# A change to a kernel

A Trainium2 kernel in Tile. Each change is traced through the code before it is run; then its result is given, and at the end why.

## The inputs

From the reference program:

~~~python
D_MODEL = 1024
BATCH = 1
SEQ = 1024
DEPTH = 1
CTX_LEN = 256
GRID_W = 64
N_HEADS = 16
N_KV_HEADS = 4
GROUP = N_HEADS // N_KV_HEADS
HEAD_DIM = D_MODEL // N_HEADS
ATTN_WIDTH = N_HEADS * HEAD_DIM
KV_WIDTH = N_KV_HEADS * HEAD_DIM
WINDOW = 128
Q_BLOCK = 128
ROPE_BASE = 10000.0
CONV_WIDTH = D_MODEL
CONV_SIZE = 3
N_EXPERTS = 16
EXPERT_FF = D_MODEL
CAPACITY_FACTOR = 2
N_MOD = 6
IN_WIDTH = ATTN_WIDTH + 2 * KV_WIDTH + 3 * CONV_WIDTH + 2 * D_MODEL
EPS = 1e-6
NEG_INF = -1e30
kernel_name = "hybrid_gated_swa_shortconv_ecmoe_dit"
_drawn_inputs = setup_inputs
def setup_inputs(seed: int = 0) -> dict:
    key = jax.random.key(seed)
    ks = jax.random.split(key, 20)
    f32 = jnp.float32
    def nrm(k, shape, scale):
        return jax.random.normal(k, shape, f32) * scale
    return {
        'x': nrm(ks[0], (BATCH, SEQ, D_MODEL), 1.0),
        'c': nrm(ks[1], (BATCH, D_MODEL), 1.0),
        'ctx': nrm(ks[2], (BATCH, CTX_LEN, D_MODEL), 1.0),
        'c_ctx': nrm(ks[3], (D_MODEL,), 1.0),
        'w_mod': nrm(ks[4], (DEPTH, D_MODEL, N_MOD * D_MODEL), 0.5 * D_MODEL ** -0.5),
        'b_mod': nrm(ks[5], (DEPTH, N_MOD * D_MODEL), 0.02),
        'norm1_g': 1.0 + nrm(ks[6], (DEPTH, D_MODEL), 0.02),
        'w_in': nrm(ks[7], (DEPTH, D_MODEL, IN_WIDTH), D_MODEL ** -0.5),
        'attn_sink': nrm(ks[8], (DEPTH, N_KV_HEADS, GROUP), 0.5),
        'conv_w': nrm(ks[9], (DEPTH, CONV_SIZE, CONV_WIDTH), CONV_SIZE ** -0.5),
        'w_proj_attn': nrm(ks[10], (DEPTH, ATTN_WIDTH, D_MODEL), ATTN_WIDTH ** -0.5),
        'w_proj_conv': nrm(ks[11], (DEPTH, CONV_WIDTH, D_MODEL), CONV_WIDTH ** -0.5),
        'w_out': nrm(ks[12], (DEPTH, D_MODEL, D_MODEL), D_MODEL ** -0.5),
        'norm2_g': 1.0 + nrm(ks[13], (DEPTH, D_MODEL), 0.02),
        'w_router': nrm(ks[14], (DEPTH, D_MODEL, N_EXPERTS), D_MODEL ** -0.5),
        'w_exp_gate': nrm(ks[15], (DEPTH, N_EXPERTS, D_MODEL, EXPERT_FF), D_MODEL ** -0.5),
        'w_exp_up': nrm(ks[16], (DEPTH, N_EXPERTS, D_MODEL, EXPERT_FF), D_MODEL ** -0.5),
        'w_exp_down': nrm(ks[17], (DEPTH, N_EXPERTS, EXPERT_FF, D_MODEL), EXPERT_FF ** -0.5),
        'final_norm_g': 1.0 + nrm(ks[18], (D_MODEL,), 0.02),
    }
def setup_inputs(seed=0):
    import zlib
    import numpy as np
    out = dict(_drawn_inputs(seed))
    spreads = {}
    factors = {'ctx': 15.206,
     'b_mod': 2.909,
     'norm1_g': 6.835,
     'attn_sink': 8.0,
     'norm2_g': 43.393,
     'final_norm_g': 8.52,
     'c_ctx': 4.507}
    for name, (base, spread) in spreads.items():
        noise = np.random.default_rng([zlib.crc32(name.encode()), seed]).standard_normal(out[name].shape)
        drawn = base * np.exp(spread * noise) if base else spread * noise
        out[name] = jnp.asarray(drawn.astype(out[name].dtype))
    for name, factor in factors.items():
        out[name] = (out[name] * factor).astype(out[name].dtype)
    return out
~~~

## The kernel

This version passes the check below. Parts that the changes do not touch are left out, as marked.

~~~python
from contextlib import ExitStack, nullcontext
import concourse.bass as bass
import concourse.tile as tile
from concourse import mybir
from concourse._compat import with_exitstack
from concourse.masks import make_identity
F32 = mybir.dt.float32
FR = mybir.dt.float32r
BF = mybir.dt.bfloat16
I32 = mybir.dt.int32
AF = mybir.ActivationFunctionType
OP = mybir.AluOpType
PSUM = bass.MemoryType.PSUM
DRAM = bass.MemoryType.DRAM
T, D, L = 1024, 1024, 256
NT, NK = T // 128, D // 128
H, G, HD = 16, 4, 64
# ... lines 18 to 22 left out
def hybrid_layer(ctx, tc, x, c, cx, c_ctx, w_mod, b_mod, norm1_g, w_in, attn_sink, conv_w,
                 w_pa, w_pc, w_out, norm2_g, w_router, w_g, w_u, w_d, final_g,
# ... lines 25 to 37 left out
    consts = ctx.enter_context(tc.tile_pool(name="consts", bufs=1))
    ps = ctx.enter_context(tc.tile_pool(name="ps", bufs=1, space=PSUM))
    dram = ctx.enter_context(tc.tile_pool(name="dram", bufs=1, space=DRAM))
    wide = ExitStack()
    def new_wide():
        wide.close()
        return wide.enter_context(tc.tile_pool(name="wide", bufs=1, space=PSUM, side="right", reuse_waits="tile"))
    psa = new_wide()
    def psA():
        return psa.tile([128, 1024], F32, name="psA", bufs=2)
    def psT():
        return ps.tile([128, 512], F32, name="psT", bufs=2)
    banks = ExitStack()
    def new_banks():
        banks.close()
        return banks.enter_context(tc.tile_pool(name="banks", bufs=1, space=PSUM, reuse_waits="tile"))
    def one_tile():
        return new_banks().tile([128, 1024], F32, name="pair")
    def two_tiles():
        pool = new_banks()
        return [lambda n=n: pool.tile([128, 512], F32, name=n) for n in ("psB", "psF")]
    psB, psF = two_tiles()
    qd = dram.tile([G, NT, 128, 512], F32, name="qd")
    kd = dram.tile([G, 128, 2, T + L], F32, name="kd")
# ... lines 62 to 67 stand in the diff
    yd = dram.tile([NK, 128, T], F32, name="yd")
    sums = [dram.tile([4, NK // 2, 128, 512], F32, name=f"sums{i}") for i in range(2)]
    xd = dram.tile([4, 2, 128, 4, 512], F32, name="xd")
    mc_cm = tc.tile_pool(name="mc", bufs=1)
    mc = mc_cm.__enter__()
    stage_cm = tc.tile_pool(name="stage", bufs=1)
    stage = stage_cm.__enter__()
    hx_cm = tc.tile_pool(name="hx", bufs=1)
    hxp = hx_cm.__enter__()
    for kh, th in ((0, 0), (1, 1), (0, 1), (1, 0)):
        for hl in range(2):
            hxp.tile([128, 4, 512], F32, name=f"x{hl}{kh}{th}")
    X = {}
    xc_cm = tc.tile_pool(name="xc", bufs=1, side="right")
    xcp = xc_cm.__enter__()
    qk_cm = tc.tile_pool(name="qk", bufs=1, side="right", reuse_waits="tile")
    qk = qk_cm.__enter__()
    xts, wms = {}, {}
    def x_dma(t):
        if t < 4:
            if t % 2 == 0:
                xts[t] = hxp.tile([128, 2, D], F32, name=("x011", "x111")[t // 2])
                xts[t], xts[t + 1] = xts[t][:, 0], xts[t][:, 1]
        elif t < 6:
            xts[t] = qk.tile([128, D], F32, name=("v2", "t2")[t - 4])
        elif t < NT:
            if t == 6:
                xts[6] = xcp.tile([128, 2, D], F32, name="hcl")
                xts[6], xts[7] = xts[6][:, 0], xts[6][:, 1]
        else:
            xts[t] = xcp.tile([128, D], F32, name="xt", bufs=2)
# ... lines 99 to 101 left out
    def mod_load(n):
# ... lines 103 to 107 left out
        for part in ((slice(0, 4), slice(4, 8)) if n == 0 else (slice(0, 8),)):
            nc.sync.dma_start(out=wms[n][:, part], in_=src[:, part])
    crow = xcp.tile([16, 128], F32, name="crow")
    rows = stage.tile([48, 128], F32, name="gs", bufs=2)
    bm = b_mod.rearrange("o (j k p) -> (o j k) p", p=128, k=8)
# ... lines 113 to 132 left out
    prow = psT()
# ... lines 134 to 149 left out
    onehot = consts.tile([128, 4], F32, name="onehot")
    jsh = mc.tile([128, 10], I32, name="jsh")
    ksh = mc.tile([128, 8], F32, name="ksh")
    def small_tables():
# ... lines 154 to 157 left out
        prow = psT()
        nc.tensor.transpose(prow[:, 0:48], rows, ident[0:48, 0:48])
        nc.vector.tensor_copy(out=cols[:, 24:48], in_=prow[:, 24:48])
        nc.vector.tensor_scalar(nsink, sink, -1.0, None, op0=OP.mult)
        nc.vector.memset(ones, 1.0)
        for i in range(3):
            nc.vector.tensor_scalar(onehot[:, i:i + 1], ones, float(i == 1), None, op0=OP.mult)
    def first_cols():
        prow = psT()
# ... lines 167 to 181 left out
    hch = xcp.tile([128, NK, L], FR, name="hch")
    hcl = xcp.tile([128, NK, L], FR, name="hcl")
# ... lines 184 to 190 left out
    def norm_sum(t):
        xn = xts[t]
        junk = psA() if t < 4 else qk.tile([128, D], F32, name="t1", bufs=2)
        nc.scalar.activation(out=junk, in_=xn, func=AF.Square, accum_out=ss[:, t:t + 1])
        nc.vector.tensor_scalar(ss[:, t:t + 1], ss[:, t:t + 1], 1.0 / D, EPS, op0=OP.mult, op1=OP.add)
        nc.gpsimd.tensor_tensor(out=rr[:, t:t + 1], in0=ss[:, t:t + 1], in1=nhalf[:, 0:1], op=OP.pow)
    def norm_mult(t):
        nc.vector.tensor_scalar(xts[t], xts[t], rr[:, t:t + 1], None, op0=OP.mult)
# ... lines 199 to 207 left out
    def mod_mult(n, h):
# ... lines 209 to 211 left out
        wh, wl = mws.pop((n, h))
# ... lines 213 to 216 left out
    def mod_take(jb):
        mr = xcp.tile([4, 512], F32, name="mr")
        nc.vector.tensor_copy(out=mr, in_=mps.pop(jb))
# ... lines 220 to 225 left out
    def mod_cols(jb, pc):
# ... lines 227 to 233 left out
        nc.vector.tensor_tensor(out=mA[:, k2], in0=mA[:, k2], in1=bc(cols[:, 16 + jb * 2:18 + jb * 2]), op=OP.mult)
        nc.vector.tensor_tensor(out=mS[:, k2], in0=ms[:, 0], in1=bc(cols[:, jb * 2:2 + jb * 2]), op=OP.add)
    def turn_cols(ts, k):
        pt = psT()
# ... lines 238 to 240 left out
    def modulate(pt, k, dh, dl, s):
        mt = qk.tile([128, 512], F32, name="ks", bufs=2)[:, 0:pt.shape[-1]]
        A, S = mA[:, k, s:s + 1], mS[:, k, s:s + 1]
        nc.scalar.activation(out=dh, in_=pt, func=AF.Identity, scale=A, bias=S)
        if k % 2:
            nc.scalar.activation(out=mt, in_=pt, func=AF.Identity, scale=A, bias=S)
        else:
            nc.vector.tensor_scalar(mt, pt, A, S, op0=OP.mult, op1=OP.add)
        nc.vector.tensor_tensor(out=dl, in0=mt, in1=dh.bitcast(F32), op=OP.subtract)
    def modulate_part(pt, k, hf):
        if k % 4 == 0:
            for hl in range(2):
                X[hl, k // 4, hf] = hxp.tile([128, 4, 512], FR, name=f"x{hl}{k // 4}{hf}")
        modulate(pt, k, X[0, k // 4, hf][:, k % 4], X[1, k // 4, hf][:, k % 4], 0)
# ... lines 255 to 261 left out
    def gate_half(blk, half, st):
        if half == 1 and blk + 1 < 2 * NK:
            gate_load(blk + 1)
        wh, wl = st[blk]
        pf = psB() if "alone" in st and half == 1 else psF()
        ts = slice(half * 512, half * 512 + 512)
        for k in range(NK):
            mm3(wh[:, k], wl[:, k], [(pf, X[0, k // 4, half][:, k % 4], X[1, k // 4, half][:, k % 4])],
                first=(k == 0), last=(k == NK - 1))
            if k < NK - 1:
                yield
        gs = stage.tile([128, 512], F32, name="gs", bufs=2)
        nc.scalar.copy(out=gs, in_=pf)
        nc.sync.dma_start(out=gd[blk // 8, blk % 8, :, ts], in_=gs)
        yield
    def filler():
        for n in range(2 * 2 * NK):
            yield from gate_half(n // 2, n % 2 ^ (n // 2 == 2 * NK - 1), gst)
    fill = filler()
    def pour(n):
        for _ in range(n):
            next(fill, None)
# ... lines 284 to 296 left out
    for jb in range(4):
        wraw.append(wpart_load(KV0, jb))
# ... lines 299 to 307 left out
    def rope_pair(pv, nh, t0):
# ... lines 309 to 311 left out
        nc.vector.tensor_tensor(out=t1, in0=pv, in1=cosb[:, t0:t0 + 2, None, :].to_broadcast([128, 2, nh, HD]),
                                op=OP.mult)
        pr = pv.rearrange("p t h (a s f) -> p t h a s f", a=2, s=2)
        t2r = t2.rearrange("p t h (a s f) -> p t h a s f", a=2, s=2)
        for s in range(2):
            for t in range(2):
                nc.vector.tensor_tensor(out=t2r[:, t, :, :, s], in0=pr[:, t, :, :, 1 - s],
                                        in1=sinb[:, t0 + t, None, :, s].to_broadcast([128, nh, 2, 16]), op=OP.mult)
# ... lines 320 to 334 left out
    def kv_post(pa, ci, t0):
# ... lines 336 to 355 left out
        for t in range(2):
            for hl, kx in ((0, kh), (1, kl)):
                pt = psT().bitcast(FR)
                for g in range(G):
                    nc.tensor.transpose(pt[:, g * 128:(g + 1) * 128], kx[:, t, g].rearrange("p a d -> p (a d)"), identr)
                ks = qk.tile([128, G, 128], FR, name="ks", bufs=2)
                eng = nc.vector.tensor_copy if hl else nc.scalar.copy
                eng(out=ks, in_=pt.bitcast(F32).rearrange("p (g b) -> p g b", g=G))
                nc.scalar.dma_start(out=kd[:, :, hl, (kc + t) * 128:(kc + t + 1) * 128].rearrange("g p f -> p g f"),
                                    in_=ks.bitcast(F32))
    def q_post(pa, qg, t0):
# ... lines 367 to 370 left out
        for t in range(2):
            for gg in range(2):
                pt = psT().bitcast(FR)
# ... lines 374 to 376 left out
                qs = qk.tile([128, 512], FR, name="ks",bufs=2) if gg else qk.tile([128, 512], FR, name="qs", bufs=2)
                eng = nc.vector.tensor_copy if gg else nc.scalar.copy
                eng(out=qs, in_=pt.bitcast(F32))
                nc.scalar.dma_start(out=qd[qg * 2 + gg, t0 + t], in_=qs.bitcast(F32))
    wg = []
    acc = [acc_pair(psA()), acc_pair(psA())]
    def step(k, pairs):
        for a in pairs:
            for t in range(2):
                nat_part(acc[a][:, t], wg, hx(0), hx(1), 2 * a + t, k)
    with tc.manual_schedule(engines={mybir.EngineType.PE, mybir.EngineType.DVE, mybir.EngineType.Activation}):
# ... lines 388 to 443 left out
        acc.append(acc_pair(one_tile()))
        for k in range(NK):
            modulate_part(pts[k], k, 1)
            if k + 2 < NK:
                pts.append(turn_cols(range(4, NT), k + 2))
# ... lines 449 to 452 left out
    kv_post(acc[0], 0, 0)
    todo = [(KV0, hx(0), hx(1), 6, kv_post, 0), (KV0, hc(hch), hc(hcl), 0, kv_post, 1)]
    for qg in range(2):
        for t0 in range(0, NT, 2):
            todo.append((qg * 512, hx(0), hx(1), t0, q_post, qg))
    wc0 = KV0
    lates = [lambda: kv_post(acc[1], 0, 2), lambda: kv_post(acc[2], 0, 4)]
    for n, (c0, ah, al, t0, post, arg) in enumerate(todo):
# ... lines 461 to 471 left out
        if n == 0:
            lates.pop(0)()
        lates.pop(0)()
# ... lines 475 to 481 left out
        lates.append(lambda p=post, pa=pa, a=arg, t=t0: p(pa, a, t))
    late = lates.pop()
    late()
    pour(16)
    qk_cm.__exit__(None, None, None)
    xc_cm.__exit__(None, None, None)
    at_cm = tc.tile_pool(name="at", bufs=1, side="right", reuse_waits="tile")
    at = at_cm.__enter__()
    class Unit:
        def __init__(self, g, i):
# ... lines 492 to 498 left out
            self.q2 = at.tile([128, 512], FR, name="q2", bufs=4)
            (nc.sync if g or i > 1 else nc.gpsimd).dma_start(out=self.q2.bitcast(F32), in_=qd[g, i])
            if i == 0 and g > 0:
                self.load_v(g)
            self.l4 = at.tile([128, 4], F32, name="l4", bufs=4)
            self.nm4 = at.tile([128, 4], F32, name="nm4", bufs=4)
            self.pr = []
            self.th = {}
            self.po = None
        def load_k(self, g):
            kvt[g] = (at.tile([128, 2, T + L], FR, name="k2t", bufs=2), at.tile([128, 10, 128], FR, name="v2t", bufs=2))
            (nc.sync if g else nc.gpsimd).dma_start(out=kvt[g][0].bitcast(F32), in_=kd[g])
        def load_v(self, g):
            nc.sync.dma_start(out=kvt[g][1].bitcast(F32), in_=vd[g])
        def scores(self, h):
            n, g = self.n, self.g
            mo = {0: 1, NT - 1: 5}.get(self.i, 0)
            sp = psA()
            lq = self.q2[:, h * 128:(h + 1) * 128]
# ... lines 518 to 530 stand in the diff
            es = at.tile([128, 4], F32, name="es", bufs=2)
            l4 = self.l4
            nc.vector.tensor_tensor(out=es, in0=sink[:, self.g * 4:self.g * 4 + 4], in1=self.nm4, op=OP.add)
            nc.scalar.activation(out=es, in_=es, func=AF.Exp)
            nc.vector.tensor_tensor(out=l4, in0=l4, in1=es, op=OP.add)
            nc.vector.reciprocal(out=l4, in_=l4)
            for h in range(4):
                nc.gpsimd.tensor_scalar(self.pr[h], self.pr[h], l4[:, h:h + 1], 1.0, op0=OP.mult, op1=OP.mult)
        def turn(self, ci):
            pt = psT()
            for h in range(4):
                nc.tensor.transpose(pt[:, h * 128:(h + 1) * 128], self.pr[h][:, ci * 128:(ci + 1) * 128], ident)
            th = at.tile([128, 512], FR, name="th", bufs=3)
            tl = at.tile([128, 512], FR, name="tl", bufs=3)
            nc.scalar.copy(out=th, in_=pt)
            nc.vector.tensor_tensor(out=tl, in0=pt, in1=th.bitcast(F32), op=OP.subtract)
            self.th[ci] = (th, tl)
        def values(self, ci):
            if ci == 0:
                self.po = psB()
            th, tl = self.th.pop(ci)
            last = len(self.chunks) - 1
            nc.tensor.matmul(self.po, lhsT=self.v2t[:, self.chunks[ci]], rhs=th, start=(ci == 0), stop=False)
# ... lines 554 to 565 stand in the diff
        add, sub = ((lambda o, a, b, op=op: nc.gpsimd.tensor_tensor(out=o, in0=a, in1=b, op=op)) for op in (OP.add, OP.subtract))
        r = [raw_tile(), raw_tile()]
        t1, t2, t3, t4 = r[0][:, 0:512], r[0][:, 512:1024], r[1][:, 0:512], r[1][:, 512:1024]
        sub(t1, part(0, 0, 1), part(0, 0, 0))
        sub(t2, part(1, 0, 1), part(1, 0, 0))
        add(t1, t1, t2)
        yield
        sub(t3, part(0, 1, 1), part(0, 0, 1))
        sub(t4, part(1, 1, 1), part(1, 0, 1))
        add(t3, t3, t4)
        yield
        sub(t2, part(0, 1, 1), t1)
        add(t2, t2, part(1, 1, 1))
        sub(t4, part(0, 1, 0), t2)
        add(t4, t4, part(1, 1, 0))
        yield
        for n in range(2):
            hi = stage.tile([128, 2, 512], FR, name="whi", bufs=2)
            lo = stage.tile([128, 2, 512], FR, name="wlo", bufs=2)
            rv = r[n].rearrange("p (a b) -> p a b", a=2)
            nc.scalar.copy(out=hi, in_=rv)
            nc.vector.tensor_tensor(out=lo, in0=rv, in1=hi.bitcast(F32), op=OP.subtract)
            for hl, v in ((0, hi), (1, lo)):
                nc.sync.dma_start(out=xd[n * 2:n * 2 + 2, hl, :, ks].rearrange("n p f -> p n f"), in_=v.bitcast(F32))
    def sums_of(eng, which, ks, p11, p12, p21, p22):
        for o_, a, b in ((p11, p12, p11), (p12, p22, p12), (p22, p22, p11), (p21, p21, p22)):
            eng.tensor_tensor(out=o_, in0=a, in1=b, op=OP.subtract)
# ... lines 593 to 650 stand in the diff
    msk = at.tile([128, 9, 128], F32, name="msk")
    nc.gpsimd.dma_start(out=msk, in_=masks)
    units.append(Unit(*order[1]))
    units[0].load_v(0)
    for u in units:
        for h in range(4):
            u.scores(h)
# ... lines 658 to 663 stand in the diff
        units.append(nxt)
        nch = len(cur.chunks)
        for s in range(nch + 1):
            if s < nch:
                cur.turn(s)
            if nxt and s < 4:
                nxt.scores(s)
                if s == 3:
# ... lines 672 to 682 stand in the diff
    mp = mp_cm.__enter__()
    def mp_slot(i):
        return mp.tile([128, 1024], F32, name=f"mp{i}")
    tx_cm = tc.tile_pool(name="tx", bufs=1, side="right", reuse_waits="tile")
    tx = tx_cm.__enter__()
    gst["alone"] = True
    for n, nm in ((0, "t1"), (2, "t3"), (3, "t4"), (1, "t2")):
        X[nm] = [tx.tile([128, 4, 512], FR, name=f"{nm}{hl}") for hl in range(2)]
        for hl in range(2):
            nc.sync.dma_start(out=X[nm][hl].bitcast(F32), in_=xd[n, hl])
            pour(3)
    pour(1000)
    banks.close()
    wide.close()
    psB, psF = two_tiles()
    psa = new_wide()
    def spread_row(dst, src):
        nc.sync.dma_start(out=dst[0:1], in_=src)
        for hf in range(2):
            hs = slice(hf * 512, hf * 512 + 512)
            pt = psT()
# ... lines 704 to 716 left out
    tmpp = tmp_cm.__enter__()
    tt = nc.vector.tensor_tensor
    cols3 = [(w_in, c0 + m * 128) for m in range(4) for c0 in (C0, U0, B0)]
    cols3 += [(w, m * 128) for w in (w_pa, w_pc) for m in range(4)]
    NP = len(cols3)
    k0, k1 = slice(0, 4), slice(4, 8)
    def split2(src, hi, lo):
        nc.scalar.copy(out=hi, in_=src)
        tt(out=lo, in0=src, in1=hi.bitcast(F32), op=OP.subtract)
        return hi, lo
    def split_big(src):
        return split2(src, *[stage.tile([128, 8, 128], FR, name=nm, bufs=2) for nm in ("whi", "wlo")])
    class Pair:
# ... lines 730 to 735 left out
        def sums13(self):
            r0, r1 = self.r
            self.sa = raw_tile().rearrange("p (a b) -> p a b", a=8)
            tt(out=self.sa[:, k0], in0=r1[:, k0], in1=r1[:, k1], op=OP.add)
            tt(out=self.sa[:, k1], in0=r0[:, k0], in1=r1[:, k0], op=OP.subtract)
# ... lines 741 to 744 left out
        def sums24(self):
            r0, r1 = self.r
            tt(out=r1[:, k0], in0=self.sa[:, k0], in1=r0[:, k0], op=OP.subtract)
            tt(out=r1[:, k1], in0=r0[:, k1], in1=r1[:, k0], op=OP.subtract)
# ... lines 749 to 752 left out
        def banks(self):
            self.b = [psT(), psT(), psB(), psF()] if self.n % 2 else [psa.tile([128, 512], F32, name=f"w{c}") for c in range(4)]
# ... lines 755 to 759 left out
        def quad(self, q):
            b = self.b
            i, hs, p, u = ((0, h1, b[0], self.u2), (1, h0, b[1], self.u2), (1, h1, self.p57, self.u2), (0, h0, b[3], None))[q]
            if self.kind == 0:
                if q == 0:
                    st["cs"] = [mp_slot(0), mp_slot(1)]
                o_ = st["cs"][i][:, hs]
                if u is None:
                    nc.scalar.copy(out=o_, in_=p)
                else:
                    tt(out=o_, in0=p, in1=u, op=OP.add)
                return
            if self.kind < 3:
                o_ = st["cs" if self.kind == 1 else "y"][i][:, hs]
            else:
                o_ = mps[self.m + 4 * i][:, hs]
            if u is not None:
                v = self.v[q % 2] if self.n == NP - 1 else tmp()
                tt(out=v, in0=p, in1=u, op=OP.add)
                p = v
                if self.n == 11:
                    later.append((q, o_, p))
                    return
                if self.kind < 4 and self.n >= 10:
                    nc.gpsimd.tensor_tensor(out=o_, in0=p, in1=o_, op=OP.mult)
                    self.y_out(q)
                    return
            if self.kind == 4:
                v = p if u is not None else self.v[q % 2] if self.n == NP - 1 else tmp()
                tt(out=v, in0=p, in1=self.sig[q], op=OP.mult)
                tt(out=o_, in0=o_, in1=v, op=OP.add)
                return
            tt(out=o_, in0=p, in1=o_, op=OP.mult)
            self.y_out(q)
        def y_out(self, q):
            if self.kind == 2 and q > 1:
                i = 3 - q
                nc.sync.dma_start(out=yd[self.m + 4 * i], in_=st["y"][i])
                if q == 3:
                    st["ys"] = (1, self.m, *[st["y"][a][:, b] for a in range(2) for b in (h0, h1)])
        def conv(self, i, part):
            if part == 0:
                if i == 0:
                    st["y"] = [mp_slot(2), mp_slot(3)]
                self.cw = [cols[:, 24 + s * 8 + self.m + 4 * i:25 + s * 8 + self.m + 4 * i] for s in range(3)]
            z, o_, cw = st["cs"][i], st["y"][i], self.cw
            if part == 0:
                nc.scalar.activation(out=o_, in_=z, func=AF.Copy, scale=cw[1])
                nc.vector.scalar_tensor_tensor(out=o_[:, 1:], in0=z[:, :-1], scalar=cw[0], in1=o_[:, 1:], op0=OP.mult, op1=OP.add)
            else:
                nc.vector.scalar_tensor_tensor(out=o_[:, :-1], in0=z[:, 1:], scalar=cw[2], in1=o_[:, :-1], op0=OP.mult, op1=OP.add)
# ... lines 811 to 822 left out
    def o_late(ks):
        st["o"] = o_rows(ks, mp_slot(7), [stage.tile([128, 512], F32, name="gs", bufs=2) for th in range(2)])
    takes = (("t1", (tx, "t1")), ("t3", (tx, "t3")), ("b11", (0, 0)), ("b22", (1, 1)), ("t4", (tx, "t4")), ("t2", (tx, "t2")), ("b21", (1, 0)))
    opsets = [{nm: X[nm] for nm in ("t1", "t2", "t3", "t4")}, {}, {}]
    for kh, th in ((0, 0), (1, 0), (1, 1)):
        opsets[0][f"b{kh + 1}{th + 1}"] = [X[hl, kh, th] for hl in range(2)]
    def op_load(which, j):
        nm, at_ = takes[j]
        if nm[0] == "t":
            hi, lo = (tx.tile([128, 4, 512], FR, name=f"{nm}{hl}") for hl in range(2))
            src = sums[which][("t1", "t3", "t2", "t4").index(nm)].rearrange("k p f -> p k f")
        else:
            kh, th = at_
            hi, lo = (hxp.tile([128, 4, 512], FR, name=f"x{hl}{kh}{th}") for hl in range(2))
            ts = slice(th * 512, th * 512 + 512)
            if which:
                src = yd[kh * 4:kh * 4 + 4, :, ts].rearrange("k p f -> p k f")
            else:
                src = od[kh * 512:kh * 512 + 512, ts].rearrange("(k p) f -> p k f", p=128)
        nc.sync.dma_start(out=lo.bitcast(F32), in_=src)
        opsets[which + 1][nm] = [hi, lo]
    def op_split(which, j):
# ... lines 845 to 848 left out
        for eng, ks in parts:
            nc.scalar.copy(out=hi[:, ks], in_=lo[:, ks].bitcast(F32))
            eng.tensor_tensor(out=lo[:, ks], in0=lo[:, ks].bitcast(F32), in1=hi[:, ks].bitcast(F32), op=OP.subtract)
    st, prev, later = {}, None, []
    def late_mults():
        for q, o_, p in later:
            nc.gpsimd.tensor_tensor(out=o_, in0=p, in1=o_, op=OP.mult)
        prev.y_out(2)
        prev.y_out(3)
    mps = [None] * NK
    turn = {}
    def at_turn(n, slot, f):
        turn.setdefault(n * 7 + slot, []).append(f)
    for which, n in ((0, 12), (1, 16)):
        for j in range(7):
            at_turn(n - 1, j + 1, lambda which=which, j=j: op_load(which, j))
            at_turn(n - 1, j + (5 if (which, j) == (0, 2) else 4), lambda which=which, j=j: op_split(which, j))
# ... lines 866 to 871 stand in the diff
        at_turn(0, b + 3, lambda: sums_out(*st["o"]))
    at_turn(12, 5, late_mults)
    def gate_rows(p):
        for i in range(2):
            m = p + 4 * i
            mps[m] = mp_slot((0, 4, 2, 6)[p] + i)
            nc.sync.dma_start(out=mps[m], in_=gd[0, m])
    def gate_sigmoid(p):
        for i in range(2):
            nc.scalar.activation(out=mps[p + 4 * i], in_=mps[p + 4 * i], func=AF.Sigmoid)
    for p in range(4):
        at_turn(12 + p, 1, lambda p=p: gate_rows(p))
        at_turn(12 + p, 5, lambda p=p: gate_sigmoid(p))
    rtc = stage.tile([128, 2, NK], F32, name="rtc")
    wr = stage.tile([128, NK, E], F32, name="wr")
    wrg = stage.tile([128, NK, 2, E], FR, name="wrg")
    bb = stage.tile([128, E], F32, name="bb")
    def router_load():
        nc.sync.dma_start(out=wr, in_=w_router.rearrange("(k p) e -> p k e", p=128))
        nc.sync.dma_start(out=rtc, in_=rowd[1:3].rearrange("j (k p) -> p j k", p=128))
    at_turn(13, 2, router_load)
    wo_raw = []
    def wo_load(j, t):
        k = KO[j]
        nc.sync.dma_start(out=t, in_=w_out[k * 128:(k + 1) * 128])
        wo_raw.append(t)
    woh, wol = [None] * NK, [None] * NK
    def out_weight(j):
# ... lines 900 to 903 left out
        tt(out=wol[k], in0=wo_raw[j], in1=woh[k].bitcast(F32), op=OP.subtract)
# ... lines 905 to 910 left out
    at_turn(NP - 1, 2, lambda: wo_load(2, stage.tile([128, 1024], F32, name="whi", bufs=2)))
    for j in range(3):
        at_turn(NP - 1, 3 + j, lambda j=j: early_weight(j))
    KO = (0, 4, 1, 5, 2, 6, 3, 7)
    in_order = tc.manual_schedule(engines={mybir.EngineType.PE, mybir.EngineType.DVE, mybir.EngineType.Activation,
                                           mybir.EngineType.Pool, mybir.EngineType.SP})
    in_order.__enter__()
# ... lines 918 to 920 left out
    for n in range(NP):
# ... lines 922 to 926 left out
        for slot in range(7):
# ... lines 928 to 945 left out
            elif slot == 1:
# ... lines 947 to 950 left out
                tt(out=cur.p57, in0=cur.b[1], in1=cur.s5, op=OP.add)
            elif slot == 2:
# ... lines 953 to 963 left out
            elif slot == 3:
# ... lines 965 to 967 left out
            elif slot == 4:
# ... lines 969 to 977 left out
            elif slot == 5:
# ... lines 979 to 981 left out
                if not last:
                    cur.u2 = tmp()
                    tt(out=cur.u2, in0=cur.b[2], in1=cur.s1, op=OP.add)
            elif slot == 6:
                if nxt:
                    nxt.sums24()
            for f in turn.pop(n * 7 + slot, ()):
                f()
        prev, cur = cur, nxt
    assert not turn
    tmp_cm.__exit__(None, None, None)
    tx_cm.__exit__(None, None, None)
    me_cm = tc.tile_pool(name="me", bufs=1, side="right", reuse_waits="tile")
    mep = me_cm.__enter__()
# ... lines 996 to 999 left out
    def merged_lo(m, qs):
        for q in qs:
            tt(out=ml[q][m // 4][:, m % 4], in0=mps[m][:, q * 256:(q + 1) * 256], in1=mh[q][m // 4][:, m % 4].bitcast(F32),
# ... lines 1003 to 1017 left out
    tt(out=prev.u2, in0=prev.b[2], in1=prev.s1, op=OP.add)
# ... lines 1019 to 1028 left out
    rp = rp_cm.__enter__()
    g1r = stage.tile([128, 1024], F32, name="wlo", bufs=2)
    bcast_row(g1r, rowd[0:1])
    sh2r = stage.tile([128, 1024], F32, name="whi", bufs=2)
    g2nr = stage.tile([128, 1024], F32, name="whi", bufs=2)
    bcast_row(sh2r, rowd[1:2])
    bcast_row(g2nr, rowd[2:3])
# ... lines 1036 to 1041 left out
    ro = ro_cm.__enter__()
# ... lines 1043 to 1050 left out
    def out_proj(t, js, pa, cs=halves):
        ts = slice((t % 2) * 128, (t % 2) * 128 + 128)
        for j in js:
            k = KO[j]
            for a, ws in ((mh, (woh, wol)), (ml, (woh,))):
                for w in ws:
                    for s in cs:
                        nc.tensor.matmul(pa[:, s], lhsT=a[t // 2][k // 4][:, k % 4, ts], rhs=w[k][:, s],
                                         start=(j == 0 and a is mh and w is woh), stop=(j == NK - 1 and a is ml))
# ... lines 1060 to 1063 left out
    def residual(x1t, pa, cs=slice(0, 1024)):
        nc.vector.tensor_tensor(out=pa[:, cs], in0=pa[:, cs], in1=g1r[:, cs], op=OP.mult)
        nc.vector.tensor_tensor(out=x1t[:, cs], in0=x1t[:, cs], in1=pa[:, cs], op=OP.add)
    def square(t, x1t, pa, cs, acc):
        nc.scalar.activation(out=pa[:, cs], in_=x1t[:, cs], func=AF.Square, accum_out=acc)
    def norm(t):
        nc.vector.tensor_scalar(ss2[:, t:t + 1], ss2[:, t:t + 1], 1.0 / D, EPS, op0=OP.mult, op1=OP.add)
# ... lines 1071 to 1073 left out
    def normed(t, x1t):
        nc.vector.scalar_tensor_tensor(out=x1t, in0=x1t, scalar=r2[:, t:t + 1], in1=g2nr, op0=OP.mult, op1=OP.mult)
        nc.gpsimd.tensor_tensor(out=x1t, in0=x1t, in1=sh2r, op=OP.add)
        nc.gpsimd.dma_start(out=hd[t * 128:(t + 1) * 128], in_=x1t)
    def turn_x1(x1t, k0, kn):
        pt = psT()[:, 0:kn * 128]
        for j in range(kn):
            nc.tensor.transpose(pt[:, j * 128:(j + 1) * 128], x1t[:, (k0 + j) * 128:(k0 + j + 1) * 128], ident)
        eng = nc.scalar.copy if k0 % 8 == 0 else nc.vector.tensor_copy
        xT = stage.tile([128, 4, 128], F32, name="gs", bufs=2)
        eng(out=xT[:, 0:kn], in_=pt.rearrange("p (a b) -> p a b", a=kn))
        return [xT[:, j] for j in range(kn)]
    def turn_split(x1t):
        lo = stage.tile([128, NK, 128], FR, name="wlo", bufs=2)
        xT = []
        for kk in (slice(0, 4), slice(4, 8)):
            pt = psT()
# ... lines 1091 to 1099 left out
    def logits(xT):
        pl = psT()[0:2 * E, 0:128]
# ... lines 1102 to 1107 left out
    def route_turned(t, lT):
        pl = psT()[:, 0:2 * E]
        nc.tensor.transpose(pl, lT, ident[0:2 * E, 0:2 * E])
        route(t, pl)
    def route_mm(xT, pl, ks):
        for k in ks:
            nc.tensor.matmul(pl, lhsT=xT[k], rhs=wr[:, k], start=(k == 0), stop=(k == NK - 1))
    def route(t, pl):
        sm = ro.tile([128, 2], F32, name="sm", bufs=2)
        lg = ro.tile([128, E], F32, name="lg", bufs=2)
        nc.vector.scalar_tensor_tensor(out=lg, in0=pl[:, 0:E], scalar=r2[:, t:t + 1], in1=bb, op0=OP.mult, op1=OP.add)
        if t < NT - 1:
            nc.vector.scalar_tensor_tensor(out=lg, in0=pl[:, E:2 * E], scalar=r2[:, t:t + 1], in1=lg, op0=OP.mult, op1=OP.add)
        nc.vector.tensor_reduce(out=sm[:, 0:1], in_=lg, axis=mybir.AxisListType.X, op=OP.max, negate=True)
        nc.scalar.activation(out=lg, in_=lg, func=AF.Exp, bias=sm[:, 0:1], accum_out=sm[:, 1:2])
        nc.vector.reciprocal(out=sm[:, 1:2], in_=sm[:, 1:2])
        rep = ro.tile([128, E, 8], F32, name="rep", bufs=2)
        nc.vector.tensor_scalar(rep, lg[:, :, None].to_broadcast([128, E, 8]), sm[:, 1:2], None, op0=OP.mult)
        nc.vector.tensor_copy(out=aff[:, t], in_=rep[:, :, 0])
        reps[t] = rep
    def repeat(t):
        ts = slice(t * 128, (t + 1) * 128)
        nc.tensor.transpose(pair[:, ts], reps.pop(t).rearrange("p e j -> p (e j)"), ident)
# ... lines 1131 to 1133 left out
    def router_row():
        pl = psT()
# ... lines 1136 to 1139 left out
        nc.vector.tensor_tensor(out=wr, in0=wr, in1=rtc[:, 1, :, None].to_broadcast([128, NK, E]), op=OP.mult)
# ... lines 1141 to 1143 left out
    def router_spread(bc):
        pl = psT()
# ... lines 1146 to 1182 left out
    for t in range(2, NT - 1):
# ... lines 1184 to 1187 left out
        if t == 2:
            in_order.__exit__(None, None, None)
        with tc.manual_schedule(engines={mybir.EngineType.PE, mybir.EngineType.DVE, mybir.EngineType.Activation}):
            if t == 2:
# ... lines 1192 to 1196 left out
                normed(0, xs.pop(0))
# ... lines 1198 to 1209 left out
            normed(t - 1, xs.pop(t - 1))
# ... lines 1211 to 1217 left out
    pas = [psa.tile([128, 512 if n < 2 else 1024], F32, name=f"part{n}")[:, 0:parts[n].stop - parts[n].start] for n in (2, 0, 1)]
    pas = pas[1:] + pas[:1]
    def part(n, js):
        ts = slice((t % 2) * 128, (t % 2) * 128 + 128)
        for j in js:
            k = KO[j]
            for a, ws in ((mh, (woh, wol)), (ml, (woh,))):
                for w in ws:
                    nc.tensor.matmul(pas[n], lhsT=a[t // 2][k // 4][:, k % 4, ts], rhs=w[k][:, parts[n]],
                                     start=(j == 0 and a is mh and w is woh), stop=(j == NK - 1 and a is ml))
    def residual_part(n):
        cs, pa = parts[n], pas[n]
        nc.vector.tensor_tensor(out=pa, in0=pa, in1=g1r[:, cs], op=OP.mult)
# ... lines 1231 to 1234 left out
    with tc.manual_schedule(engines={mybir.EngineType.PE, mybir.EngineType.DVE, mybir.EngineType.Activation}):
        part(0, range(0, 5))
        repeat(t - 2)
        xT = turn_split(xs[t - 1])
        part(0, range(5, NK))
        residual_part(0)
        part(1, range(2))
        lT = logits(xT)
        part(1, range(2, 4))
        route_turned(t - 1, lT)
        square_part(0)
        normed(t - 1, xs.pop(t - 1))
        part(1, range(4, NK))
# ... lines 1248 to 1250 left out
        part(2, range(3))
        pl = psT()[:, 0:E]
# ... lines 1253 to 1256 left out
        part(2, range(3, 6))
        xT += turn_x1(x1t, 4, 7 - 4)
        nc.vector.tensor_tensor(out=sst, in0=ssp[:, 0:1], in1=ssp[:, 1:2], op=OP.add)
        nc.vector.tensor_scalar(sst, sst, 1.0 / D, EPS, op0=OP.mult, op1=OP.add)
        part(2, range(6, NK))
# ... lines 1262 to 1265 left out
        nc.vector.scalar_tensor_tensor(out=sst, in0=ssp[:, 2:3], scalar=1.0 / D, in1=sst, op0=OP.mult, op1=OP.add)
# ... lines 1267 to 1280 left out
    for nm, shape in (("xeh", [128, NK, 128]), ("xel", [128, NK, 128])):
# ... lines 1282 to 1293 left out
    def load_unit(eng):
        n = unit_no[0]
        unit_no[0] += 1
        pool, nm = early[n] if n < len(early) else ring[(n - len(early)) % len(ring)]
        raw = pool.tile([128, 1024], F32, name=nm)
        (w, e), k = mats[n // NK], n % NK
        eng.dma_start(out=raw, in_=w[e][k * 128:k * 128 + 128])
        loaded.append(raw)
    split_no = [0]
    def wunit():
# ... lines 1304 to 1307 left out
        hi = mo.tile([128, 1024], FR, name="part", bufs=8)
        lo = mo.tile([128, 1024], FR, name="part", bufs=8)
        nc.scalar.copy(out=hi, in_=raw)
        eng = nc.gpsimd if split_no[0] <= 3 else nc.vector
        eng.tensor_tensor(out=lo, in0=raw, in1=hi.bitcast(F32), op=OP.subtract)
# ... lines 1313 to 1417 left out
    def transpose_split(src, n):
        h_ = mo.tile([128, NK, 128], FR, name=n + "h", bufs=1)
        l_ = mo.tile([128, NK, 128], FR, name=n + "l", bufs=1)
        for kk in range(2):
# ... lines 1422 to 1425 left out
            ks = slice(kk * 4, kk * 4 + 4)
# ... lines 1427 to 1488 left out
    hh, _ = gate_up(0, lambda: [pick([e]) for e in range(2, 4)])
    first.__exit__(None, None, None)
    turn_x(1)
    for e in range(E):
        prev = hh
        if e + 1 < E:
            if e + 2 < E:
                fetch(e + 2)
            hh, tt = gate_up(e + 1, lambda: transpose_split(prev, "hh"))
# ... lines 1498 to 1501 left out
        else:
            tt = transpose_split(prev, "hh")
# ... lines 1504 to 1506 left out
        if e == E - 2:
            identb = mo.tile([128, 128], BF, name="part", bufs=8)
            nc.scalar.copy(out=identb, in_=ident)
            oneh = one_hot(E - 1)
            po = psT().bitcast(BF)
# ... lines 1512 to 1523 left out
    yt = [mo.tile([128, 1024], FR, name="part", bufs=8) for _ in range(2)]
# ... lines 1525 to 1539 left out
        o_ = mo.tile([128, 1024], F32, name="part", bufs=8)
# ... lines 1541 to 1561 left out
def _tables():
    import numpy as np
    row = np.repeat(np.arange(T // 64, dtype=np.float32), 64)
# ... lines 1565 to 1591 left out
def kernel(**inputs):
# ... lines 1593 to 1599 left out
    for name, a in [(n, inputs[n]) for n in _INS] + list(zip(_TABS, _tables())):
        a = _np.ascontiguousarray(a)
        arrays[f"in_{name}_dram"] = a
        args.append(nc.dram_tensor(f"in_{name}_dram", a.shape, _mybir.dt.from_np(a.dtype), kind="ExternalInput").ap())
    for i, (shape, dtype) in enumerate(_OUTS):
        dt = _mybir.dt.from_np(_np.dtype(dtype))
        args.append(nc.dram_tensor(f"out_{i}_dram", shape, dt, kind="ExternalOutput").ap())
# ... lines 1607 to 1611 left out
~~~

## The check

Each version is built for the chip and then run in the instruction-level simulator with its race detector on. The run must end, and the outputs must be finite and agree with the reference within bounds. A version can fail by a data race, a semaphore race, a deadlock, NaN or inf, wrong values, a read of memory that it has not written, or a refusal by the build. The simulator fills memory that was never written with NaN and refuses most reads of bytes that still belong to an earlier tile. Tile gives a tile its slot at its first write; tiles of one tag take their slots in the order in which the code first writes them, while other ready work may be reordered; a deadlock over slots is found when the kernel is built.

## Change 1, to the kernel above

~~~diff
--- before.py
+++ after.py
@@ -62,6 +62,7 @@
     vd = dram.tile([G, 128, 10, 128], F32, name="vd")
     od = dram.tile([H * HD, T], F32, name="od")
     rowd = dram.tile([4, D], F32, name="rowd")
+    rowp = dram.tile([4, 128, D], F32, name="rowp")
     hd = dram.tile([T, D], F32, name="hd")
     md = dram.tile([T, D], F32, name="md")
     gd = dram.tile([2, NK, 128, T], F32, name="gd")
@@ -518,13 +519,12 @@
             for (o, k0, kn) in ((512 - n, self.js[0] * 128, n), (512, T, L)):
                 nc.tensor.matmul(sp[:, o:o + kn], lhsT=lq, rhs=self.k2t[:, 0, k0:k0 + kn], start=True, stop=False)
                 nc.tensor.matmul(sp[:, o:o + kn], lhsT=lq, rhs=self.k2t[:, 1, k0:k0 + kn], start=False, stop=True)
-            sn = at.tile([128, 640], F32, name="sn", bufs=3)[:, 0:n + L]
+            p = at.tile([128, 640], F32, name="p", bufs=12)[:, 0:n + L]
             nc.vector.tensor_tensor_reduce(
-                out=sn, in0=sp[:, 512 - n:768],
+                out=p, in0=sp[:, 512 - n:768],
                 in1=msk.rearrange("p a b -> p (a b)")[:, mo * 128:mo * 128 + n + L], op0=OP.add, op1=OP.min,
                 scale=-0.125, scalar=nsink[:, g * 4 + h:g * 4 + h + 1], accum_out=self.nm4[:, h:h + 1])
-            p = at.tile([128, 640], F32, name="p", bufs=12)[:, 0:n + L]
-            nc.scalar.activation(out=p, in_=sn, func=AF.Exp, scale=-1.0, bias=self.nm4[:, h:h + 1],
+            nc.scalar.activation(out=p, in_=p, func=AF.Exp, scale=-1.0, bias=self.nm4[:, h:h + 1],
                                  accum_out=self.l4[:, h:h + 1])
             self.pr.append(p)
         def normalise(self):
@@ -554,12 +554,11 @@
             nc.tensor.matmul(self.po, lhsT=self.v2t[:, self.chunks[ci]], rhs=tl, start=False, stop=(ci == last))
             if ci == last:
                 g, i, po = self.g, self.i, self.po
-                ot = at.tile([64, 512], F32, name="ot", bufs=2)
-                oo = at.tile([64, 512], F32, name="oo", bufs=2)
+                ot = at.tile([64, 512], F32, name="ot", bufs=3)
                 nc.scalar.copy(out=ot, in_=po[64:128])
-                nc.vector.tensor_tensor(out=oo, in0=po[0:64], in1=ot, op=OP.add)
+                nc.vector.tensor_tensor(out=ot, in0=po[0:64], in1=ot, op=OP.add)
                 nc.sync.dma_start(out=od[g * 256:(g + 1) * 256, i * 128:(i + 1) * 128].rearrange("(h d) q -> d h q", h=4),
-                                  in_=oo.rearrange("d (h q) -> d h q", h=4))
+                                  in_=ot.rearrange("d (h q) -> d h q", h=4))
     def x_sums(ks):
         def part(hl, kh, th):
             return X[hl, kh, th].bitcast(F32)[:, ks]
@@ -593,58 +592,52 @@
     def sums_out(which, ks, p11, p12, p21, p22):
         for n, p in enumerate((p11, p12, p22, p21)):
             nc.sync.dma_start(out=sums[which][n, ks], in_=p)
-    def o_rows(ks, p1, p2):
-        nc.sync.dma_start(out=p1, in_=od[ks * 128:(ks + 1) * 128])
+    def o_rows(ks, p1, p2, eng=nc.sync):
+        eng.dma_start(out=p1, in_=od[ks * 128:(ks + 1) * 128])
         for th in range(2):
-            nc.sync.dma_start(out=p2[th], in_=od[512 + ks * 128:512 + (ks + 1) * 128, th * 512:th * 512 + 512])
+            eng.dma_start(out=p2[th], in_=od[512 + ks * 128:512 + (ks + 1) * 128, th * 512:th * 512 + 512])
         return 0, ks, p1[:, 0:512], p1[:, 512:1024], *p2
     os_cm = tc.tile_pool(name="os", bufs=1)
     osp = os_cm.__enter__()
     def mod_row(n):
         part = n + 2
-        acc = osp.tile([128, 1024], F32, name="o1")
         def load(k):
-            w = osp.tile([128, 1024], F32, name="o2")
+            w = osp.tile([128, 1024], F32, name="w", bufs=2)
             nc.gpsimd.dma_start(out=w, in_=w_mod[k * 128:(k + 1) * 128, part * 1024:part * 1024 + 1024])
-            return w
-        w = load(0)
-        yield
+            ws.append(w)
+        if n == 0:
+            load(0)
+            load(1)
+            yield
+        acc = osp.tile([128, 1024], F32, name="acc", bufs=2)
         for k in range(NK):
+            w = ws.pop(0)
             nc.gpsimd.tensor_scalar(w if k else acc, w, sf[:, 0, k:k + 1], 1.0, op0=OP.mult, op1=OP.mult)
             if k:
                 nc.gpsimd.tensor_tensor(out=acc, in0=w, in1=acc, op=OP.add)
-            if k < NK - 1:
-                w = load(k + 1)
-                yield
-        small = osp.tile([128, 1024], F32, name="o2")
-        br, nr = small[0:2, 0:512], small[0:2, 512:1024]
-        nc.gpsimd.dma_start(out=br, in_=b_mod[:, part * 1024:part * 1024 + 1024].rearrange("o (h f) -> (o h) f", h=2))
-        if part == 4:
-            nc.gpsimd.dma_start(out=nr, in_=norm2_g.rearrange("o (h f) -> (o h) f", h=2))
-        yield
-        pf = psT()[0:2]
-        for hf in range(2):
-            nc.tensor.matmul(pf, lhsT=onehot[:, 1 - hf:3 - hf], rhs=acc[:, hf * 512:hf * 512 + 512], start=(hf == 0), stop=(hf == 1))
-        nc.vector.tensor_tensor(out=br, in0=pf, in1=br, op=OP.add)
-        if part == 4:
-            nc.vector.scalar_tensor_tensor(out=br, in0=br, scalar=1.0, in1=nr, op0=OP.add, op1=OP.mult)
-        nc.sync.dma_start(out=rowd[n].rearrange("(h f) -> h f", h=2), in_=br)
-        yield
+            if k == NK - 1:
+                nc.gpsimd.dma_start(out=rowp[n], in_=acc)
+            if k < NK - 2:
+                load(k + 2)
+            elif n < 3:
+                part = n + 3
+                load(k + 2 - NK)
+            yield
+    ws = []
     def pool_work():
         for n in range(4):
             yield from mod_row(n)
         for ks in range(4):
             yield from x_sums(ks)
-        for ks in range(2):
-            yield from o_sums(ks)
     def o_sums(ks):
-        o1, o2 = (osp.tile([128, 2, 512], F32, name=f"o{a}") for a in (1, 2))
-        o = o_rows(ks, o1.rearrange("p a b -> p (a b)"), [o2[:, 0], o2[:, 1]])
+        o1, o2 = (osp.tile([128, 2, 512], F32, name=nm, bufs=2) for nm in ("acc", "w"))
+        o = o_rows(ks, o1.rearrange("p a b -> p (a b)"), [o2[:, 0], o2[:, 1]], nc.gpsimd)
         yield
         sums_of(nc.gpsimd, *o)
         sums_out(*o)
         yield
     pool_left = pool_work()
+    o_left = (None for ks in range(2) for _ in o_sums(ks))
     kvt = {}
     order = [(g, i) for g in range(G) for i in range(NT)]
     units = [Unit(*order[0])]
@@ -658,6 +651,8 @@
             pour(1)
         u.normalise()
     del gst["alone"]
+    pool_order = tc.manual_schedule(engines={mybir.EngineType.Pool})
+    pool_order.__enter__()
     for n in range(len(order)):
         cur = units.pop(0)
         nxt = Unit(*order[n + 2]) if n + 2 < len(order) else None
@@ -672,11 +667,11 @@
                     nxt.normalise()
             pour(1)
             if s in (1, 4):
-                next(pool_left, None)
+                next(pool_left if n < 25 else o_left, None)
             if s > 0:
                 cur.values(s - 1)
-    for _ in pool_left:
-        pass
+    assert next(pool_left, True) and next(o_left, True)
+    pool_order.__exit__(None, None, None)
     at_cm.__exit__(None, None, None)
     os_cm.__exit__(None, None, None)
     mp_cm = tc.tile_pool(name="mp", bufs=1, side="right", reuse_waits="tile")
@@ -866,6 +861,29 @@
     for m in range(4):
         at_turn(3 * m + 4, 2, lambda: sums_of(nc.vector, *st["ys"]))
         at_turn(3 * m + 4, 5, lambda: sums_out(*st["ys"]))
+    def row_load(n):
+        acc, small = mp_slot(4), mp_slot(5)
+        br, nr = small[0:2, 0:512], small[0:2, 512:1024]
+        nc.sync.dma_start(out=acc, in_=rowp[n])
+        nc.sync.dma_start(out=br, in_=b_mod[:, (n + 2) * 1024:(n + 3) * 1024].rearrange("o (h f) -> (o h) f", h=2))
+        if n == 2:
+            nc.sync.dma_start(out=nr, in_=norm2_g.rearrange("o (h f) -> (o h) f", h=2))
+        st["row"] = n, acc, br, nr
+    def row_total():
+        n, acc, br, nr = st["row"]
+        pf = psT()[0:2]
+        for hf in range(2):
+            nc.tensor.matmul(pf, lhsT=onehot[:, 1 - hf:3 - hf], rhs=acc[:, hf * 512:hf * 512 + 512], start=(hf == 0), stop=(hf == 1))
+        tt(out=br, in0=pf, in1=br, op=OP.add)
+        if n == 2:
+            nc.vector.scalar_tensor_tensor(out=br, in0=br, scalar=1.0, in1=nr, op0=OP.add, op1=OP.mult)
+    def row_out():
+        n, acc, br, nr = st["row"]
+        nc.sync.dma_start(out=rowd[n].rearrange("(h f) -> h f", h=2), in_=br)
+    for n in range(4):
+        at_turn(2 * n, 6, lambda n=n: row_load(n))
+        at_turn(2 * n + 2, 2, row_total)
+        at_turn(2 * n + 2, 5, row_out)
     for ks, b in ((2, 17), (3, 38)):
         at_turn(0, b - 5, lambda ks=ks: o_late(ks))
         at_turn(0, b, lambda: sums_of(nc.vector, *st["o"]))
~~~

### Trace

1. The hunks in order.
- (a) DRAM `rowp` [4,128,D] is added.
- (b) In `scores`, tag `sn` (3 bufs) goes; DVE writes `p` and the Exp runs in place on `p`.
- (c) In `values`, tag `oo` goes; `ot` has 3 bufs and the add is in place.
- (d) `o_rows` takes an engine. `mod_row` keeps only the scaled sum, with tags `w` and `acc` at 2 bufs, and stores 128 partial rows in `rowp`. The matmul, bias and `rowd` store leave it.
- (e) `o_sums` uses tags `acc`/`w`, loads on gpsimd, and runs from a second iterator `o_left`.
- (f) A Pool-only `manual_schedule` wraps the attention loop. The drain becomes an assert.
- (g) `row_load`, `row_total` and `row_out` are placed on turns, with `mp4`, `mp5` and a `psT` bank.

2. In-place scores. `tensor_tensor_reduce` writes `p[:, 0:n+L]` in full, with in0 in PSUM and in1 (`msk`) in SBUF, so only one PSUM input. The `activation(out=p, in_=p, ... scale=-1.0, bias=self.nm4...)` reads the same elements it overwrites, with identical shape and step. Does the 12-buffer count still hold now that DVE makes the first write? At unit n the live ones are n, n+1 and n+2, four each: 12. The first `p` of unit n+2 needs a slot of unit n-1, whose last `turn` came in trip n-1, earlier in the code. It holds.

3. `ot`. ScalarE copies `po[64:128]` into `ot` on partitions 0–63; then DVE adds `po[0:64]` to `ot` in place. Inputs are one PSUM and one SBUF. The sync DMA reads `ot` afterwards, and Tile orders the cross-engine pairs. Three slots rotate by release. Values are the same as with `oo`.

4. Space. `os` held `o1`+`o2` = 8192 bytes per partition and now holds 4×4096 = 16384, up 8192. In `at`, `sn` gave back 3×2560 = 7680, and `ot`+`oo` went from 4×2048 to 3×2048, giving 2048. The sum is 8192−9728 = −1536. Both pools live over the attention loop, so the peak there falls.

5. `mod_row` by hand. n=0: `load(0)`, `load(1)`, yield. k=0: w0 is popped, `acc = w0*sf`, then `load(2)` takes w0's slot, whose only reader precedes it in Pool's order. k=5: `load(7)`. k=6: `part = 3`, `load(0)` of the next row. k=7: w7 is added, `rowp[0]` is stored, then `load(1)` of part 3. Then n=1 starts with `part = 3` and `ws` holding its blocks 0 and 1. For n=3 neither branch runs at k=6 and 7, so `ws` ends empty. Is `part` seen by `load` as changed? `load` is a closure over `mod_row`'s local, so yes. `ws = []` executes before the generator is first advanced. The rows match the old sums.
`acc` with 2 bufs: row n+1's first write goes to the other slot, or waits for row n-1's DMA.

6. Does every generator finish before the assert? `mod_row` yields 9, 8, 8, 8 = 33. `x_sums` yields 3 times in each of four, 12 more. That is 45 yields, so call 46 exhausts. Units have 4 or 5 chunks (the edge and the middle), so s reaches 4 in every unit; two calls per unit, and n<25 gives 50. `o_sums` yields 2 per ks: 4, and call 5 exhausts; n=25..31 gives 14. The assert evaluates `True and True`.

7. Does `o_sums` read `od` rows before they are written? ks=0 reads rows 0–127 and 512–639, ks=1 rows 128–255 and 640–767: g=0 and g=2. The g=2 units are n=16..23, and the last `values` of n=23 falls in trip 23. The first read is at n=25, s=1. The rows are written in code before, and Tile tracks the DRAM tile from sync to gpsimd; the wait is on the completion semaphore, not queue order.
`o1` and `o2` take tags `acc` and `w`, same 4096 bytes. Prior holders ended with `rowp[3]` and w7. Fine.

8. Could Pool in code order deadlock? Suspicion: `o_rows` on Pool's queue waits for `od`, which waits for PE, DVE and ACT work on unit 23. That work needs `normalise` of unit 23, issued in trip 21, earlier on Pool. The `x_sums` tiles wait for earlier raw or stage tiles. For each new Pool operation of `mod_row` and `o_sums` the dependence points backwards, so likely no cycle closes. How many raw buffers exist is in a left-out line; r[1] is still first written one trip after r[0], as before.

9. The rows in the product phase. `row_load(n)` sits at turn 2n slot 6, `row_total` at turn 2n+2 slot 2, `row_out` at turn 2n+2 slot 5. Is `st["row"]` overwritten too early? `row_load(1)` is at turn 2 slot 6, after `row_out` of row 0 at turn 2 slot 5. Last: row 3 is loaded at turn 6, out at turn 8. NP = 12+8 = 20, so all keys are popped and `assert not turn` holds.

10. `mp4`/`mp5`. Printed users: `cs` takes 0 and 1, `y` takes 2 and 3, `o_late` 7, and `gate_rows(1)` takes 4 and 5 at turn 13. Row 3 leaves at turn 8. Between rows, the SP write of a new `mp5` waits for the DMA that read `br`. No overlap in printed lines.

11. `row_total` operands. `onehot` columns are 0, 1, 0: hf=0 gives (1,0) and hf=1 gives (0,1), so row hf of `pf` is the column sum of that half. start/stop cover one bank, two fp32 matmuls into a `psT` nobody else shares, so the zero region holds no other group (the Trainium skill's PSUM page makes clearing bank-wide). `tt` is bound to vector's tensor_tensor before turn 2 and rebound only much later. `nr` is loaded only for n=2, where it is read.

12. Does that `psT` collide with the pairs? Odd pairs hold `[psT(), psT(), psB(), psF()]`, even ones use `psa`. `row_total` runs in turns 2, 4, 6, 8, so the current pair is on `psa`, but the previous odd pair's b[0], b[1] may still await `quad`. PE is in manual order: if both reads were issued after slot 2, PE would wait on a DVE read queued behind `row_total`'s own add. The slots of `quad` are left out. Printed evidence: u2 is made at slot 5 of a pair's own turn, so quads fall in the next turn; `late_mults` at turn 12 slot 5 needs pair 11's three sums finished by then. `quad(0)` frees b[0], and one freed slot suffices. Nothing printed puts it after slot 2; the point stays open.

13. Readers of `rowd`. `router_load` reads rows 1 and 2 at turn 13, after their `row_out` at turns 4 and 6. `bcast_row(g1r, rowd[0:1])` and the others come after the turns. `spread_row`'s printed text takes its source as an argument, and its callers are not printed.

14. Weighing. No printed line shows a fault. The riskiest new access is `row_total`'s `psT` beside the previous pair's banks; the even turn numbers `2 * n + 2` against `if self.n % 2` close the current-pair half, while the previous pair's reads are in unseen lines. If it failed, a slot deadlock at build would come first. The forecast is a pass.

Verdict before the run: it passes the check (chance of passing: 77 in 100).

### Result

The version passed the check.

## Why change 1 passed

A near version produced NaN or inf:

~~~text
NonfiniteError: od_72 has 32768 nan elements, 50%
~~~

From that version to this one:

~~~diff
--- before.py
+++ after.py
@@ -630,6 +630,4 @@
         for ks in range(4):
             yield from x_sums(ks)
-        for ks in range(2):
-            yield from o_sums(ks)
     def o_sums(ks):
         o1, o2 = (osp.tile([128, 2, 512], F32, name=nm, bufs=2) for nm in ("acc", "w"))
@@ -640,4 +638,5 @@
         yield
     pool_left = pool_work()
+    o_left = (None for ks in range(2) for _ in o_sums(ks))
     kvt = {}
     order = [(g, i) for g in range(G) for i in range(NT)]
@@ -669,8 +668,8 @@
             pour(1)
             if s in (1, 4):
-                next(pool_left, None)
+                next(pool_left if n < 25 else o_left, None)
             if s > 0:
                 cur.values(s - 1)
-    assert next(pool_left, None) is None
+    assert next(pool_left, True) and next(o_left, True)
     pool_order.__exit__(None, None, None)
     at_cm.__exit__(None, None, None)
@@ -883,5 +882,5 @@
         nc.sync.dma_start(out=rowd[n].rearrange("(h f) -> h f", h=2), in_=br)
     for n in range(4):
-        at_turn(2 * n, 3, lambda n=n: row_load(n))
+        at_turn(2 * n, 6, lambda n=n: row_load(n))
         at_turn(2 * n + 2, 2, row_total)
         at_turn(2 * n + 2, 5, row_out)
~~~

The easiest break is `o_sums` reading `od` too early. `mod_row` now yields 9+8+8+8 = 33 times and `x_sums` 12, so call 46 exhausts `pool_left`. With two calls per unit, call 46 falls at n=22, s=4.

The near version chained `o_sums` there. Its load takes `od[512 + ks * 128:...]`, rows of g=2, written by units 16 to 23. At that point unit 22 had not reached its last `values` (s=5), and unit 23 came later. Columns 768 to 1023 were unwritten: 128 × 256 = 32768, half of the 128 × 512 block for th=1, exactly the message's count and share.

`next(pool_left if n < 25 else o_left, None)` prevents this: the first load is issued at n=25, s=1, after unit 23's store in the code, so Tile sees a write to wait for. A read placed before its writer in the code gets no such dependence. Calls at n=25 to 31 number 14, and five exhaust `o_left`.

In the kernel before the change, `mod_row` yielded 10 times per row: 40+12 = 52, so `o_sums` began at call 53, n=26. Trimming the yields removed that distance. The rule follows from the code and the message.

On a chip. No chip run of this version is shown, and a pass in the simulator leaves that open.

The trace in hindsight. Steps 6 and 7 decided it: 45 yields, exhaustion at call 46, and `od` read only from n=25 after unit 23.

Step 8 is false in "r[1] is still first written one trip after r[0]". `x_sums` starts at calls 34, 37, 40 and 43; from 37 and 43 the next call is in the same trip, so r[1] follows one call later.

Step 14 ranked `row_total`'s `psT` as the riskiest access; step 7's `od` read was the one the near version's message reports. By the code, its `row_load` at slot 3 also broke step 9's order: `row_load(1)` at turn 2 slot 3 replaces `st["row"]` before row 0's `row_out` at slot 5, so `rowd[0]` is never written; the move to slot 6 mends that. Step 12 rested on the left-out slots of `quad`, and step 8 on the unseen raw buffer count; the pass settles that neither deadlocks in the build or simulator.

To carry over. When a generator stepped by a loop loses yields, recount the call at which each later stage starts, and check that every DRAM block it reads is written earlier in the code.
